# A change to a kernel

A Trainium2 kernel in Tile. Each change is traced through the code before it is run; then its result is given, and at the end why.

## The inputs

From the reference program:

~~~python
D_MODEL = 2048
BATCH = 1
SEQ = 256
DEPTH = 2
N_EVEN = (DEPTH + 1) // 2
N_ODD = DEPTH // 2
N_MEM = 256
ROPE_THETA = 500000.0
ROT_FRAC = 4
EPS = 1e-6
Q_BLOCK = 128
MLA_HEADS = 8
MLA_Q_RANK = 512
MLA_KV_RANK = 256
MLA_NOPE = 128
MLA_ROPE = 64
MLA_V = 128
MOBA_HEADS = 8
MOBA_DH = 128
MOBA_BLOCK = 256
MOBA_TOPK = 3
MOBA_QCHUNK = 32
SWA_HEADS = 16
SWA_KV_HEADS = 2
SWA_DH = 64
SWA_WINDOW = 128
DIL_HEADS = 6
DIL_DH = 128
DIL_PATTERNS = ((128, 1), (512, 4), (2048, 16))
MEM_HEADS = 4
MEM_DH = 128
MEMQ_W = MEM_HEADS * MEM_DH
EVEN_VW = MLA_HEADS * MLA_V + MOBA_HEADS * MOBA_DH + MEMQ_W
EVEN_SPLITS = (MLA_Q_RANK, MLA_KV_RANK, MLA_ROPE, 3 * MOBA_HEADS * MOBA_DH, MEMQ_W, EVEN_VW)
EVEN_IN = sum(EVEN_SPLITS)
ODD_VW = SWA_HEADS * SWA_DH + DIL_HEADS * DIL_DH + MEMQ_W
ODD_SPLITS = ((SWA_HEADS + 2 * SWA_KV_HEADS) * SWA_DH, 3 * DIL_HEADS * DIL_DH, MEMQ_W, ODD_VW)
ODD_IN = sum(ODD_SPLITS)
kernel_name = "hybrid_mla_moba_swa_dilated_memory"
def setup_inputs(seed: int = 0) -> dict:
    key = jax.random.key(seed)
    ks = jax.random.split(key, 20)
    def dense(k, shape):
        return jax.random.normal(k, shape, jnp.float32) * shape[-2] ** -0.5
    def gain(k, shape):
        return 1.0 + 0.02 * jax.random.normal(k, shape, jnp.float32)
    return {
        "x": jax.random.normal(ks[0], (BATCH, SEQ, D_MODEL), jnp.float32),
        "mem": jax.random.normal(ks[1], (BATCH, N_MEM, D_MODEL), jnp.float32),
        "ev_norm_g": gain(ks[2], (N_EVEN, D_MODEL)),
        "ev_w_in": dense(ks[3], (N_EVEN, D_MODEL, EVEN_IN)),
        "ev_q_norm_g": gain(ks[4], (N_EVEN, MLA_Q_RANK)),
        "ev_w_uq": dense(ks[5], (N_EVEN, MLA_Q_RANK, MLA_HEADS * (MLA_NOPE + MLA_ROPE))),
        "ev_kv_norm_g": gain(ks[6], (N_EVEN, MLA_KV_RANK)),
        "ev_w_ukv": dense(ks[7], (N_EVEN, MLA_KV_RANK, MLA_HEADS * (MLA_NOPE + MLA_V))),
        "ev_mem_norm_g": gain(ks[8], (N_EVEN, D_MODEL)),
        "ev_w_mem_kv": dense(ks[9], (N_EVEN, D_MODEL, 2 * MEMQ_W)),
        "ev_w_out": dense(ks[10], (N_EVEN, EVEN_VW, D_MODEL)),
        "od_norm_g": gain(ks[11], (N_ODD, D_MODEL)),
        "od_w_in": dense(ks[12], (N_ODD, D_MODEL, ODD_IN)),
        "od_sinks": 0.5 * jax.random.normal(ks[13], (N_ODD, SWA_HEADS), jnp.float32),
        "od_mem_norm_g": gain(ks[14], (N_ODD, D_MODEL)),
        "od_w_mem_kv": dense(ks[15], (N_ODD, D_MODEL, 2 * MEMQ_W)),
        "od_w_out": dense(ks[16], (N_ODD, ODD_VW, D_MODEL)),
        "final_norm_g": gain(ks[17], (D_MODEL,)),
    }
def setup_inputs(seed=0):
    import zlib
    import numpy as np
    out = dict(_drawn_inputs(seed))
    spreads = {}
    factors = {'ev_norm_g': 8.0,
     'ev_q_norm_g': 8.0,
     'ev_kv_norm_g': 8.0,
     'ev_mem_norm_g': 8.0,
     'od_norm_g': 8.0,
     'od_sinks': 180.256,
     'od_mem_norm_g': 8.0,
     'final_norm_g': 22.65}
    for name, (base, spread) in spreads.items():
        noise = np.random.default_rng([zlib.crc32(name.encode()), seed]).standard_normal(out[name].shape)
        drawn = base * np.exp(spread * noise) if base else spread * noise
        out[name] = __import__('jax').numpy.asarray(drawn.astype(out[name].dtype))
    for name, factor in factors.items():
        out[name] = (out[name] * factor).astype(out[name].dtype)
    return out
~~~

## The kernel

This version passes the check below. Parts that the changes do not touch are left out, as marked.

~~~python
from collections import deque
from contextlib import ExitStack
import numpy as np
import concourse.bass as bass
import concourse.tile as tile
from concourse import mybir
from concourse._compat import with_exitstack
F32 = mybir.dt.float32
F32R = mybir.dt.float32r
AF = mybir.ActivationFunctionType
OP = mybir.AluOpType
PSUM = bass.MemoryType.PSUM
DRAM = bass.MemoryType.DRAM
S = 256
D = 2048
EPS = 1e-6
NEG = -1e30
HB = 4
RB = 4
AHEAD = HB - 1
NQK = 11
NBIG = 4
NSPL = 4
XIN, XSQ, MSQ = 9, 16, 24
LEAD = 32
WCOLS, BCOL = 1088, 24
def _cols(start, n=128):
    return np.arange(start, start + n)
class Grp:
    def __init__(self, kind, parts, order=None):
        self.kind, self.parts = kind, parts
        if kind == "b":
            if order is None:
                (_, cols, kt, _), = parts
                order = [(0, m, k) for m in range(len(cols)) for k in range(kt)]
            self.order = order
            assert len(order) % 8 == 0
            self.sizes = [1024] * (len(order) // 8)
        else:
            self.mat, self.cols, self.kt, self.rows = parts[0]
            self.nc = len(self.cols)
            self.sizes = [2 * self.nc] * (self.kt // 2)
    def pack(self, mats):
        if self.kind == "a":
            w = mats[self.mat] if self.rows is None else mats[self.mat][self.rows]
            w = w[:, self.cols].reshape(self.kt // 2, 2, 128, self.nc)
            return w.transpose(0, 2, 1, 3).reshape(-1)
        out = np.empty((len(self.order), 128, 128), np.float32)
        for i, (mat, cols, kt, rows) in enumerate(self.parts):
            w = mats[mat] if rows is None else mats[mat][rows]
            w = w[:, np.concatenate(cols)].reshape(kt, 128, len(cols), 128)
            at = [j for j, t in enumerate(self.order) if t[0] == i]
            out[at] = w[[self.order[j][2] for j in at], :, [self.order[j][1] for j in at], :]
        return out.reshape(-1, 8, 128, 128).transpose(0, 2, 1, 3).reshape(-1)
# ... lines 55 to 57 left out
def _gate0(kt):
    return _cols(4416 + kt * 128)
def _rows1():
    r = []
    for k in KORD1:
        if k < 8:
            r.append(np.concatenate([_cols(k * 64, 64), _cols((k + 8) * 64, 64)]))
        else:
            r.append(_cols(k * 128))
    return np.concatenate(r)
def _gate1(kt):
    if kt < 8:
        return 4096 + np.concatenate([_cols(kt * 64, 64), _cols((kt + 8) * 64, 64)])
    return 4096 + _cols(kt * 128)
def _plan():
    p = []
    def add(name, kind, mat, cols, kt, rows=None, order=None):
        p.append((name, Grp(kind, [(mat, cols, kt, rows)], order)))
# ... lines 76 to 135 left out
NLAY = 1280
G_EV, G_EVM, G_OD, G_ODM, G_Q, G_KV = 0, 16, 32, 48, 64, 68
def _consts():
    f = np.float32
    def tab(rot):
        inv = (f(1.0) / (f(500000.0) ** (np.arange(0, rot, 2, dtype=f) / f(rot)))).astype(f)
        ang = (np.arange(S, dtype=f)[:, None] * inv[None, :]).astype(f)
        return np.cos(ang).T.astype(f), np.sin(ang).T.astype(f)
# ... lines 144 to 159 left out
    dist = qi - ki
    def blocks(m):
        return np.concatenate([m[0:128, 0:128], m[128:256, 0:256]], axis=1)
    l0[:, 512:896] = blocks(np.where(dist >= 0, f(0), f(NEG)))
    l1 = c[:, C_LAY + NLAY:]
    c16, s16 = tab(16)
    l1[:, 0:256] = 1.0
    for p in range(128):
        r = p % 64
        if r < 16:
            l1[p, 0:256] = c16[r % 8]
            l1[p, 256:512] = -s16[r % 8] if r < 8 else s16[r % 8]
    l1[:, 512:896] = blocks(np.where((dist >= 0) & (dist <= 127), f(0), f(NEG)))
    cnt = ((dist >= 0) & (dist <= 128)).astype(f) + ((dist >= 0) & (dist % 4 == 0)) \
        + ((dist >= 0) & (dist % 16 == 0))
    ln = np.log(np.maximum(cnt, 1.0).astype(np.float64)) * np.sqrt(128.0)
    l1[:, 896:1280] = blocks(np.where(cnt > 0, ln, NEG).astype(f))
    return c
@with_exitstack
def body(ctx, tc, xr, xT, memT, memr, wall, gains, fing, sinks, consts, out):
    nc = tc.nc
    plan = _plan()
    pers = ctx.enter_context(tc.tile_pool(name="pers", bufs=1))
    wp = ctx.enter_context(tc.tile_pool(name="wp", bufs=1))
    work = ctx.enter_context(tc.tile_pool(name="work", bufs=1))
    small = ctx.enter_context(tc.tile_pool(name="small", bufs=1))
    ps = ctx.enter_context(tc.tile_pool(name="ps", bufs=1, space=PSUM))
    dram = ctx.enter_context(tc.tile_pool(name="dram", bufs=1, space=DRAM))
    ctx.enter_context(tc.manual_schedule())
    class Free:
        def __init__(self, name, n, shape, pool=None, dt=F32):
            self.name = name
            self.free = deque((pool or pers).tile(shape, dt, name=f"{name}{i}") for i in range(n))
            self.low = n
        def get(self):
            assert self.free, f"no {self.name} left"
            t = self.free.popleft()
            self.low = min(self.low, len(self.free))
            return t
        def put(self, t):
            self.free.append(t)
    pers.tile([128, LEAD], F32, name="lead")
    bufA = pers.tile([128, 18, 512], F32R, name="bufA")
    bufB = pers.tile([128, 20, 512], F32R, name="bufB")
    cst = small.tile([128, C_LAY], F32, name="cst")
    lay = small.tile([128, NLAY], F32, name="lay")
    gn = small.tile([128, 70], F32, name="gn")
    snk = small.tile([128, 2, 16], F32, name="snk")
    ones = small.tile([128, 128], F32, name="ones")
    warm = small.tile([128, 2], F32, name="warm")
    mhalf = small.tile([128, 2], F32, name="mhalf")
    Rm = small.tile([128, 256], F32, name="Rm")
    rm = small.tile([128, 2], F32, name="rm")
    kpe = [None, bufA[:, 16, :], bufA[:, 17, :]]
    kc = [None, bufB[:, 16, :]]
    vz = small.tile([128, 2, 128], F32, name="vz")
    vzr = bufB[:, 19, :].rearrange("p (a s c) -> p a s c", a=2, s=2)
    qk = Free("qk", NQK, [128, 256])
    big = Free("big", NBIG, [128, 1024])
    vr = Free("vr", 2, [128, 1024], dt=F32R)
    spl = Free("spl", NSPL, [128, 512], dt=F32R)
    osg = qk
    banks = Free("at", 4, [128, 512], ps)
    ident = cst[:, C_ID:C_ID + 128]
    x1d = dram.tile([4, 128, 1024], F32, name="x1d")
    def wtile(tag, n=256, bufs=2):
        return (small if n < 256 else work).tile([128, n], F32, name=tag, tag=tag, bufs=bufs)
    sizes, offs, kinds = [], [], []
    first = {}
    o = 0
    for name, g in plan:
        first[name] = len(sizes)
        for s in g.sizes:
            sizes.append(s)
            kinds.append(g.kind)
            offs.append(o)
            o += 128 * s
    npieces = len(sizes)
    inserts = {}
    for j in range(4):
# ... lines 240 to 254 left out
    for i in range(npieces):
        stream += inserts.get(i, [])
        if i not in early:
            stream.append(("w", i))
    X, XB = {}, {}
    st8 = {"dma": 0, "use": 0, "inflight": 0}
    raws, splits = {}, {}
    def issue(it):
        if it[0] in "we":
            i = it[1]
            n = sizes[i]
            t = wp.tile([128, 1024], F32, name="raw", tag="raw", bufs=RB)
            src = bass.AP(tensor=wall.tensor, offset=wall.offset + offs[i], ap=[[n, 128], [1, n]])
            nc.sync.dma_start(t[:, :n], src)
            raws[it] = t
        elif it[0] in "mq":
            t = wp.tile([128, 1024], F32, name="raw", tag="raw", bufs=RB)
# ... lines 272 to 274 left out
        elif it[0] == "g":
            for h in range(4):
                t = qk.get()
                GF.append(t)
                nc.sync.dma_start(t, bass.AP(tensor=fing.tensor, offset=fing.offset + 256 * (4 * it[1] + h),
                                             ap=[[0, 128], [1, 256]]))
        elif it[0] == "c":
            nc.sync.dma_start(cst, consts[:, 0:C_LAY])
            nc.sync.dma_start(lay, consts[:, C_LAY:C_LAY + NLAY])
            nc.sync.dma_start(snk[:, 0, :], bass.AP(tensor=sinks.tensor, offset=sinks.offset, ap=[[0, 128], [1, 16]]))
        else:
            t = big.get()
            nc.sync.dma_start(t, (None, xr, x1d)[it[1]][it[2]])
            X[it[1], it[2]] = t.rearrange("p (t c) -> p t c", t=2)
            XB[it[1], it[2]] = t
    def dma_ahead():
        while st8["dma"] < len(stream):
            if st8["dma"] == 1:
                nc.sync.dma_start(gn, gains)
            it = stream[st8["dma"]]
            if it[0] in "wemq":
                if st8["inflight"] == RB:
                    return
                st8["inflight"] += 1
            issue(it)
            st8["dma"] += 1
    later = []
    def consume(it, late=False):
        if it[0] in "we":
# ... lines 304 to 309 left out
            else:
                c = BCOL if kinds[i] == "b" else 0
                hi, lo = (wp.tile([128, WCOLS], F32R, name=h, tag=h, bufs=HB)[:, c:c + 1024] for h in ("hi", "lo"))
            nc.scalar.activation(hi[:, :n], raw[:, :n], AF.Copy)
            splits[i] = (hi, lo)
            def sub():
                nc.vector.tensor_tensor(lo[:, :n], raw[:, :n], hi[:, :n].bitcast(F32), op=OP.subtract)
                st8["inflight"] -= 1
                dma_ahead()
# ... lines 319 to 322 left out
        elif it[0] == "m":
# ... lines 324 to 326 left out
            for k in range(4):
                kt = 4 * j + k
                m = raw[:, 256 * k:256 * (k + 1)]
                g = gn[:, gc + kt:gc + kt + 1]
                nc.scalar.activation(dst[:, kt, 0:256], m, AF.Copy, scale=g)
                nc.vector.scalar_tensor_tensor(dst[:, kt, 256:512], m, g, dst[:, kt, 0:256].bitcast(F32),
                                               op0=OP.mult, op1=OP.subtract)
# ... lines 334 to 341 left out
    GF, nsq = [], [0, 0]
    def ensure(n, late=False):
        n = min(n, npieces)
        while n not in splits and st8["use"] < len(stream) and (n < npieces):
            it = stream[st8["use"]]
            consume(it, late and it == ("w", n))
            st8["use"] += 1
            dma_ahead()
    def sumsq(acc, src, first):
        if first:
            nc.scalar.activation(acc, src, AF.Square)
        else:
            n = src.shape[-1]
            t = wtile("sq", 512, 1)
            nc.scalar.activation(t[:, 0:n], src, AF.Square)
            nc.vector.tensor_tensor(acc, acc, t[:, 0:n], op=OP.add)
    active, queue = [], deque()
    ctl = {"i": 0, "gap": 0, "pace": 5, "max": 4, "heads": 0}
    def launch(g):
        active.append(g)
    def head(g):
        ctl["heads"] += 1
        yield from g
        ctl["heads"] -= 1
    def run_bg():
        ctl["gap"] += 1
        if queue and ctl["heads"] < ctl["max"] and ctl["gap"] >= ctl["pace"]:
            active.append(head(queue.popleft()))
            ctl["gap"] = 0
        for g in list(active):
            try:
                next(g)
            except StopIteration:
                active.remove(g)
    mmring = deque()
    def mmtile():
        if len(mmring) == 4:
            mmring.popleft()["force"]()
        mmring.append({})
        return ps.tile([128, 512], F32, name="mm", tag="mm", bufs=4), mmring[-1]
    def g_evac(slots, evac):
        it = evac()
        left = [1]
        def force():
            if left:
                left.clear()
                for _ in it:
                    pass
        for r in slots:
            r["force"] = force
        yield
        while left:
            try:
                next(it)
# ... lines 396 to 399 left out
    def step(halves):
        i = ctl["i"]
        ensure(i)
        done = []
        halves(*splits[i], 0, done)
        while later:
            later.pop(0)()
        for g in done:
# ... lines 408 to 411 left out
        del splits[i]
        ensure(i + AHEAD, True)
        for g in done:
            launch(g)
        run_bg()
        ctl["i"] = i + 1
    pos = {"g": 0}
    def run(name, xv, evac):
# ... lines 420 to 423 left out
        if g.kind == "b":
# ... lines 425 to 427 left out
            def piece(chunk):
                def mm(hi, lo, half, done):
                    for s, (u, m, kt) in list(enumerate(chunk))[4 * half:4 * half + 4]:
# ... lines 431 to 435 left out
                        c = slice(128 * s, 128 * s + 128)
                        nc.tensor.matmul(p, hi[:, c], x, start=kt == 0, stop=False, skip_group_check=True)
                        nc.tensor.matmul(p[:, 0:256], lo[:, c], x[:, 0:256], start=False,
                                         stop=last, skip_group_check=True)
# ... lines 440 to 444 left out
        else:
            n = g.nc
            def piece(k0):
                def mm(hi, lo, half, done):
# ... lines 449 to 454 left out
                    for t in range(2):
                        p = cur[t][0][:, 0:n]
                        xh = x[:, 128 * t:128 * t + 128]
                        xl = x[:, 256 + 128 * t:256 + 128 * t + 128]
                        nc.tensor.matmul(p, xh, hi[:, w], start=kt == 0, stop=False, skip_group_check=True)
                        nc.tensor.matmul(p, xh, lo[:, w], start=False, stop=False, skip_group_check=True)
                        nc.tensor.matmul(p, xl, hi[:, w], start=False, stop=kt == g.kt - 1,
                                         skip_group_check=True)
                    if kt == g.kt - 1:
                        done.append(g_evac([cur[0][1], cur[1][1]], lambda: evac(0, [cur[0][0], cur[1][0]])))
# ... lines 465 to 467 left out
    def fold(p, o, R=None):
        t = wtile("tmp", bufs=2)
        nc.scalar.activation(t, p[:, 256:512], AF.Copy)
        yield
        nc.vector.tensor_tensor(o, p[:, 0:256], t, op=OP.add)
        if R is not None:
            nc.vector.tensor_tensor(o, o, R, op=OP.mult)
    def split(src, dst):
        hi, lo = (dst[:, 0], dst[:, 1]) if len(dst.shape) == 3 else (dst[:, 0:256], dst[:, 256:512])
        nc.scalar.activation(hi, src, AF.Copy)
        yield
        nc.vector.tensor_tensor(lo, src, hi.bitcast(F32), op=OP.subtract)
    SH16 = [(i + 16) % 32 for i in range(32)]
    SH8 = [i ^ 8 if i < 16 else i for i in range(32)]
    def rope(t, cs, sn, n, mask):
        sw = wtile("rope", bufs=1)
        nc.vector.stream_shuffle(sw[0:n], t[0:n], mask)
        nc.gpsimd.tensor_tensor(t[0:n], t[0:n], cs[0:n], op=OP.mult)
        nc.gpsimd.tensor_tensor(sw[0:n], sw[0:n], sn[0:n], op=OP.mult)
        def add():
            yield
            nc.vector.tensor_tensor(t[0:n], t[0:n], sw[0:n], op=OP.add)
        launch(add())
    def rope32(t):
        rope(t, cst[:, C_R32C:C_R32C + 256], cst[:, C_R32S:C_R32S + 256], 32, SH16)
    def rope_l(t, mask):
        rope(t, lay[:, 0:256], lay[:, 256:512], 128, mask)
    def rsqrt(s, n, r, w=2):
        nc.vector.tensor_scalar(s[:, 0:w], s[:, 0:w], 1.0 / n, EPS, op0=OP.mult, op1=OP.add)
        nc.gpsimd.tensor_tensor(s[:, 2:2 + w], s[:, 0:w], mhalf[:, 0:w], op=OP.pow)
        yield
        nc.vector.tensor_tensor(s[:, 4:4 + w], s[:, 2:2 + w], s[:, 2:2 + w], op=OP.mult)
        nc.vector.tensor_tensor(s[:, 4:4 + w], s[:, 4:4 + w], s[:, 0:w], op=OP.mult)
        nc.vector.tensor_scalar(s[:, 4:4 + w], s[:, 4:4 + w], -0.5, 1.5, op0=OP.mult, op1=OP.add)
        nc.vector.tensor_tensor(r, s[:, 4:4 + w], s[:, 2:2 + w], op=OP.mult)
    def g_bcast(col, pb, R):
        rb = wtile("rb", 256, 1)
        for t in range(2):
            nc.vector.tensor_scalar(rb[:, 128 * t:128 * t + 128], ones, col[:, t:t + 1], None, op0=OP.mult)
        yield
        yield
        yield
        for t in range(2):
            nc.tensor.matmul(pb[:, 128 * t:128 * t + 128], rb[:, 128 * t:128 * t + 128], ident,
                             start=True, stop=True)
        yield
        nc.scalar.activation(R, pb[:, 0:256], AF.Copy)
        banks.put(pb)
    def g_rms(acc, n, R):
        while not banks.free:
            yield
        pc = banks.get()
        for t in range(2):
            for h in range(2):
                nc.tensor.matmul(pc[:, t:t + 1], acc[:, 256 * h + 128 * t:256 * h + 128 * t + 128], ones[:, 0:1],
                                 start=h == 0, stop=h == 1)
        s = wtile("st", 8, 8)
        yield
        nc.vector.tensor_tensor(s[:, 0:2], pc[:, 0:2], rx, op=OP.mult)
        nc.vector.tensor_tensor(s[:, 0:2], s[:, 0:2], rx, op=OP.mult)
        yield from rsqrt(s, n, s[:, 6:8])
        nc.vector.tensor_tensor(s[:, 6:8], s[:, 6:8], rx, op=OP.mult)
        yield from g_bcast(s[:, 6:8], pc, R)
    def g_rows(u, acc, n, col, R):
        while nsq[u] < 4:
            yield
        yield
        yield from g_rstd(acc, col, n)
        yield
        while not banks.free:
            yield
        yield from g_bcast(col, banks.get(), R)
    def scaled_split(t, gcol, R, dst):
        g = gn[:, gcol:gcol + 1]
        nc.gpsimd.tensor_tensor(t, t, R, op=OP.mult)
        yield
        nc.scalar.activation(dst[:, 0:256], t, AF.Copy, scale=g)
        yield
        nc.vector.scalar_tensor_tensor(dst[:, 256:512], t, g, dst[:, 0:256].bitcast(F32),
                                       op0=OP.mult, op1=OP.subtract)
    def rowsq(src, acc):
        nc.scalar.activation(wtile("sq", 512, 1), src, AF.Square, accum_out=acc)
    def g_rstd(ss, r, n):
        s = wtile("st", 8, 8)
        nc.vector.tensor_reduce(s[:, 0:2], ss[:, :, 0:4], axis=mybir.AxisListType.X, op=OP.add)
        yield from rsqrt(s, n, r)
    def g_xnorm(xi, r, dst, flag):
        def quarter(j):
            xn = X.pop((xi, j))
            for t in range(2):
                nc.vector.tensor_scalar(xn[:, t, :], xn[:, t, :], r[:, t:t + 1], None, op0=OP.mult)
            for _ in range(4):
                yield
            while len(banks.free) < 2:
                yield
            bs = [banks.get(), banks.get()]
            for h in range(2):
                for k in range(2):
                    for t in range(2):
                        c = 256 * h + 128 * k
                        nc.tensor.transpose(bs[h][:, 256 * k + 128 * t:256 * k + 128 * t + 128],
                                            xn[:, t, c:c + 128], ident)
            big.put(XB.pop((xi, j)))
            yield
            for h in range(3):
                for k in range(2):
                    kt = 4 * j + 2 * h + k
                    if h < 2:
                        nc.scalar.activation(dst[:, kt, 0:256], bs[h][:, 256 * k:256 * k + 256], AF.Copy,
                                             scale=gn[:, G_OD + kt:G_OD + kt + 1])
                    if h > 0:
                        kt -= 2
                        nc.vector.scalar_tensor_tensor(
                            dst[:, kt, 256:512], bs[h - 1][:, 256 * k:256 * k + 256], gn[:, G_OD + kt:G_OD + kt + 1],
                            dst[:, kt, 0:256].bitcast(F32), op0=OP.mult, op1=OP.subtract)
                        flag.append(kt)
                if h > 0:
                    banks.put(bs[h - 1])
                if h < 2:
                    yield
        for j in range(4):
            launch(quarter(j))
            for _ in range(5):
                yield
    Y, SG, OT = {}, {}, {}
    def put_y(kt, y):
        dst, done = Y["buf"][:, kt, :], Y["done"]
        yield from split(y, dst)
        done.add(kt)
    def g_finish(kt, po):
        if kt in SG:
            sg = SG.pop(kt)
            y = wtile("y", bufs=1)
            nc.vector.tensor_tensor(y, po[:, 0:256], sg, op=OP.mult)
            osg.put(sg)
            banks.put(po)
            yield
            yield from put_y(kt, y)
        else:
            t = osg.get()
            nc.scalar.activation(t, po[:, 0:256], AF.Copy)
            banks.put(po)
            OT[kt] = t
    def g_gate(kt, gf):
        yield
        e = wtile("e", bufs=2)
        nc.scalar.activation(e, gf, AF.Tanh, scale=0.5)
        nc.scalar.activation(e, e, AF.Copy, bias=0.5, scale=0.5)
        yield
        if kt in OT:
            o_ = OT.pop(kt)
            nc.gpsimd.tensor_tensor(gf, gf, o_, op=OP.mult)
            y = wtile("y", bufs=1)
            nc.vector.tensor_tensor(y, gf, e, op=OP.mult)
            osg.put(o_)
            yield
            yield from put_y(kt, y)
        else:
            t = osg.get()
            nc.gpsimd.tensor_tensor(t, gf, e, op=OP.mult)
            SG[kt] = t
    def gate_evac(kts, R=None):
        def evac(m, p):
            gf = wtile("gf", bufs=2)
            yield from fold(p, gf, R)
            launch(g_gate(kts[m], gf))
        return evac
    CUTS3 = (slice(0, 128), slice(128, 384))
    CUTS2 = (slice(0, 256), slice(256, 512))
    def g_softmax(sc, cuts, mask, scale, sink, out):
        P = wtile("P", 512, 4)
        s = wtile("st", 8, 8)
        out.append(P)
        if mask is None:
            nc.vector.tensor_reduce(s[:, 0:2], sc.rearrange("p (t k) -> p t k", t=2),
                                    axis=mybir.AxisListType.X, op=OP.max)
        else:
            for t, c in enumerate(cuts):
                nc.vector.tensor_tensor_reduce(P[:, c], sc[:, c], mask[:, c], 1.0, -3.0e38, OP.add, OP.max,
                                               s[:, t:t + 1])
        if sink is None:
            nc.vector.tensor_scalar(s[:, 2:4], s[:, 0:2], -scale, None, op0=OP.mult)
        else:
            nc.vector.tensor_scalar(s[:, 2:4], s[:, 0:2], -scale, snk[:, 1, sink:sink + 1],
                                    op0=OP.mult, op1=OP.min)
        yield
        src = sc if mask is None else P
        for t, c in enumerate(cuts):
            nc.scalar.activation(P[:, c], src[:, c], AF.Exp, bias=s[:, 2 + t:3 + t], scale=scale,
                                 accum_out=s[:, 4 + t:5 + t])
        if sink is not None:
            nc.scalar.activation(s[:, 6:8], s[:, 2:4], AF.Exp, bias=snk[:, 0, sink:sink + 1])
        yield
        if sink is not None:
            nc.vector.tensor_tensor(s[:, 4:6], s[:, 4:6], s[:, 6:8], op=OP.add)
        nc.vector.reciprocal(s[:, 6:8], s[:, 4:6])
        yield
        c0, c1 = cuts
        nc.scalar.activation(P[:, c1], P[:, c1], AF.Copy, scale=s[:, 7:8])
        nc.vector.tensor_scalar(P[:, c0], P[:, c0], s[:, 6:7], None, op0=OP.mult)
        yield
        yield
        yield
    def g_transposed(P, pt, blocks, out):
        for dst, b in enumerate(blocks):
            nc.tensor.transpose(pt[:, 128 * dst:128 * dst + 128], P[:, 128 * b:128 * b + 128], ident)
        T = work.tile([128, 512], F32R, name="PT", tag="PT", bufs=2)
        n = 128 * len(blocks)
        if n == 512:
            while not spl.free:
                yield
            hi, lo = T, spl.get()
            out.append((hi, lo))
        else:
            hi, lo = T[:, 0:256], T[:, 256:512]
            out.append((hi, lo, P[:, 256:n]))
        m = hi.shape[-1]
        yield
        nc.scalar.activation(hi, pt[:, 0:m], AF.Copy)
        if m < n:
            nc.scalar.activation(P[:, m:n], pt[:, m:n], AF.Copy)
        yield
        nc.vector.tensor_tensor(lo, pt[:, 0:m], hi.bitcast(F32), op=OP.subtract)
        yield
        yield
    def g_split(raws, out):
        while len(spl.free) < len(raws):
            yield
        gs = []
        for t, r, c in raws:
            u = spl.get()
            out.append(u)
            gs.append(split(t[r, c:256], u.rearrange("p (s c) -> p s c", s=2)[r, :, c:256]))
        for g in gs:
            next(g)
        yield
        for g in gs:
            next(g, None)
        yield
        yield
    def mm3(o, q, k, q0, first=True, last=True):
        for i, (a, b) in enumerate(((0, 0), (0, 256), (256, 0))):
            nc.tensor.matmul(o, q[:, a + q0:a + q0 + 128], k[:, b:b + 256], start=first and i == 0,
                             stop=last and i == 2, skip_group_check=True)
    def mm1(o, q, k, first=True, last=True):
        nc.tensor.matmul(o, q[:, 0:128], k[:, 0:128], start=first, stop=last, skip_group_check=True)
    def pv3(po, v, T, st, sp):
        for i, (a, b) in enumerate(((0, 0), (0, 1), (1, 0))):
            nc.tensor.matmul(po, v[a], T[b], start=st and i == 0, stop=sp and i == 2, skip_group_check=True)
    def pv_causal(po, v, T, st=True, sp=True):
        pv3(po[:, 0:256], v[0:2], T[0:2], st, False)
        nc.tensor.matmul(po[:, 128:256], v[2], T[2], start=False, stop=sp, skip_group_check=True)
    class Val:
        def __init__(self, n, mem=False, u=None):
            self.n, self.ready, self.given = n, True, u is not None
            self.us = [u] if self.given else [vr.get() for _ in range(1 + mem)]
            self.parts = [(u[:, 0:512], u[:, 512:1024]) for u in self.us]
            self.second = None if mem else big.get()
        def head(self, c):
            c = slice(c, c + 128)
            return [v[:, c] for v in (*self.parts[0], self.second)]
        def both(self, c, t):
            return [v[:, c:c + 128] for v in self.parts[t]]
        def drop(self):
            self.n -= 1
            if self.n == 0:
                if not self.given:
                    for u in self.us:
                        vr.put(u)
                if self.second is not None:
                    big.put(self.second)
    ALL = slice(0, 128)
    def g_causal(kt, raws, pe, V, vo, mask, scale, free):
        R = []
        yield from g_split([(t, r, (128, 0, 128)[i]) for i, (t, r) in enumerate(raws)], R)
        while not banks.free:
            yield
        b = banks.get()
        mm1(b[:, 0:128], raws[0][0], raws[1][0], True, pe is None)
        if pe is not None:
            mm1(b[:, 0:128], raws[2][0], pe[0], False, True)
        mm3(b[:, 128:384], R[0], R[1], 128, True, pe is None)
        if pe is not None:
            mm3(b[:, 128:384], R[2], pe[1], 128, False, True)
        for t in R:
            spl.put(t)
        for t in free:
            qk.put(t)
        yield
        P, T = [], []
        yield from g_softmax(b, CUTS3, mask, scale, None, P)
        yield from g_transposed(P[0], b, (0, 1, 2), T)
        pv_causal(b, V.head(vo), T[0])
        V.drop()
        yield
        yield from g_finish(kt, b)
    def g_swa(j, q, kc, scale):
        B, P, T, R = [], [], [], []
        yield from g_split([(q, ALL, 128)], R)
        while len(banks.free) < 2:
            yield
        for s in range(2):
            B.append(banks.get())
        rows = slice(0, 64), slice(64, 128)
        for s, r in enumerate(rows):
            mm1(B[s][:, 0:128], q[r], kc[0][r])
        for s, r in enumerate(rows):
            mm3(B[s][:, 128:384], R[0][r], kc[1][r], 128)
        spl.put(R[0])
        qk.put(q)
        yield
        gs = [g_softmax(B[s], CUTS3, lay[:, 512:896], scale, j + 8 * s, P) for s in range(2)]
        for _ in range(6):
            for g in gs:
                next(g)
            yield
        gs = [g_transposed(P[s], B[s], (0, 1, 2), T) for s in range(2)]
        for _ in range(4):
            for g in gs:
                next(g)
            yield
        for s in range(2):
            pv_causal(B[0], (vzr[:, 0, s], vzr[:, 1, s], vz[:, s]), T[s], s == 0, s == 1)
        banks.put(B[1])
        yield
        yield from g_finish(j, B[0])
    def g_mem(kt, q, k, V, vo, layer1=False):
        lag = 0 if V.ready else 2 * (kt - 16)
        while not V.ready:
            yield
        for _ in range(lag):
            yield
        R = []
        yield from g_split([(q, ALL, 0), (k, ALL, 0)], R)
        qk.put(q)
        if layer1:
            qk.put(k)
        else:
            km_drop()
        while not banks.free:
            yield
        b = banks.get()
        for t in range(2):
            mm3(b[:, 256 * t:256 * t + 256], R[0], R[1], 128 * t)
        for t in R:
            spl.put(t)
        yield
        P, T = [], []
        yield from g_softmax(b, CUTS2, None, 128.0 ** -0.5, None, P)
        yield from g_transposed(P[0], b, (0, 2, 1, 3), T)
        for h in range(2):
            pv3(b[:, 0:256], V.both(vo, h), [t[:, 256 * h:256 * h + 256] for t in T[0]], h == 0, h == 1)
        spl.put(T[0][1])
        V.drop()
        yield
        yield from g_finish(kt, b)
    def after(n, g):
        for _ in range(n):
            yield
        yield from g
    def v_evac(V, c0=0, n=512, r=None):
        def evac(m, cur):
            src = [p[:, c0:c0 + n] for p in cur]
            hi, lo = (v[:, 0:n] for v in V.parts[0])
            for o, t in ((hi, 0), (V.second[:, 0:n], 1)):
                if r is None:
                    nc.scalar.activation(o, src[t], AF.Copy)
                else:
                    nc.scalar.activation(o, src[t], AF.Copy, scale=r[:, t:t + 1])
            yield
            if r is None:
# ... lines 839 to 842 left out
    def vm_split(V, src):
        for t in range(2):
            nc.scalar.activation(V.parts[t][0], src[t], AF.Copy, scale=rm[:, t:t + 1])
        yield
        for t in range(2):
            hi, lo = V.parts[t]
            nc.vector.scalar_tensor_tensor(lo, src[t], rm[:, t:t + 1], hi.bitcast(F32), op0=OP.mult, op1=OP.subtract)
    nc.vector.memset(ones, 1.0)
    nc.scalar.activation(warm, ones[:, 0:2], AF.Exp)
    nc.gpsimd.memset(mhalf, -0.5)
    nc.gpsimd.memset(vz, 0.0)
    for i in range(2):
        nc.gpsimd.memset(kpe[1 + i][64 - 64 * i:128 - 64 * i].bitcast(F32), 0.0)
    dma_ahead()
    def xv(buf):
        return lambda kt: buf[:, kt, :]
    def nv(buf, flag):
        def x(kt):
            while kt not in flag:
                run_bg()
            return buf[:, kt, :]
        return x
    KM = [None] * 4
    KB = [big.get()]
    def km_evac(m, p):
        KM[m] = KB[0][:, 256 * m:256 * m + 256]
        yield from fold(p, KM[m])
    def km_drop():
        KB.append(None)
        if len(KB) == 5:
            big.put(KB[0])
    ss = small.tile([128, 2, 5], F32, name="ss")
    ssm = small.tile([128, 2, 4], F32, name="ssm")
    Rx = small.tile([128, 256], F32, name="Rx")
    Rc = small.tile([128, 256], F32, name="Rc")
    rx = small.tile([128, 2], F32, name="rx")
    QM = [None] * 4
    rflag = []
    def g_r0():
        yield from g_rows(0, ss, D, rx, Rx)
        rflag.append(1)
    def g_m0():
        yield from g_rows(1, ssm, D, rm, Rm)
        while len(VM) < 2:
            yield
        for h in range(4):
# ... lines 889 to 896 left out
    VM = []
    def vm0_evac(m, cur):
        t = big.get()
        for i in range(2):
            nc.scalar.activation(t[:, 512 * i:512 * i + 512], cur[i], AF.Copy)
        yield
        VM.append(Val(4, True))
        VM[0].ready = False
        VM.append(t)
    launch(g_r0())
    launch(g_m0())
    for _ in range(2):
# ... lines 909 to 913 left out
    def qm0_evac(m, p):
        QM[m] = qk.get()
        yield from fold(p, QM[m])
        launch(g_q0(m))
    def g_q0(m):
        while not rflag:
            yield
        yield
        nc.vector.tensor_tensor(QM[m], QM[m], Rx, op=OP.mult)
        queue.append(after(3, g_mem(YM + m, QM[m], KM[m], VM[0], 128 * m)))
    def qm_evac(m, p):
        QM[m] = qk.get()
        yield from fold(p, QM[m])
        queue.append(after(3, g_mem(YM + m, QM[m], KM[m], VM[0], 128 * m, True)))
    Y["buf"], Y["done"] = bufB, set()
    YM = 16
    run("qm0", xv(bufA), qm0_evac)
    CR = [None] * 6
# ... lines 932 to 934 left out
        for _ in range(3):
# ... lines 936 to 939 left out
        gs = [scaled_split(CR[m], gc + i, Rc, bufB[:, 8 + m, :]) for i, m in enumerate(ms)]
# ... lines 941 to 947 left out
    HALF = slice(0, 64), slice(64, 128)
    def g_kpe(t):
        gs = [split(t[r], kpe[1 + i][r]) for i, r in enumerate(HALF)]
        for g in gs:
            next(g)
        yield
        for g in gs:
            next(g, None)
        yield
        nc.scalar.activation(t[HALF[1], 128:256], t[HALF[1], 0:128], AF.Copy)
        for i, r in enumerate(HALF):
            nc.gpsimd.memset(t[HALF[1 - i], 128 * i:128 * i + 128], 0.0)
# ... lines 960 to 982 left out
    QN, QR, KN = [None] * 8, [None] * 4, [None] * 8
    causal = lay[:, 512:896]
    def mla_group(g):
        V = Val(4)
        h0 = 4 * g
        run(f"ukvv{g}", ckv, v_evac(V))
        def kn(m, p):
            KN[h0 + m] = qk.get()
            yield from fold(p, KN[h0 + m])
# ... lines 992 to 1012 left out
    for g in range(2):
        V = Val(4)
        run(f"bv{g}", xv(bufA), v_evac(V, r=rx))
        KH = {}
        def kq_evac(base, V=V, KH=KH):
            def evac(m, p):
                h = base + m // 2
                t = qk.get()
                yield from fold(p, t, Rx)
                rope32(t)
                KH[m] = t
                if m % 2:
                    queue.append(after(3, g_causal(8 + h, [(t, ALL), (KH[m - 1], ALL)], None, V, 128 * (h % 4), causal,
                                                   128.0 ** -0.5, [t, KH[m - 1]])))
            return evac
        run(f"bqk{g}", xv(bufA), kq_evac(4 * g))
    run("gC0", xv(bufA), gate_evac(range(8, 16), Rx))
    def yv(order):
        buf, done = Y["buf"], Y["done"]
        def x(k):
            kt = order[k]
            while kt not in done:
                run_bg()
            return buf[:, kt, :]
        return x
    def wo_evac(xi, j):
        def evac(m, cur):
            x = X[xi, j]
            for t in range(2):
                nc.vector.tensor_tensor(x[:, t, :], cur[t], x[:, t, :], op=OP.add)
            yield
            for t in range(2):
                rowsq(x[:, t, :], ss[:, t, j:j + 1])
            if xi == 1:
                nc.sync.dma_start(x1d[j], XB[xi, j])
            else:
                for t in range(2):
                    final_gain(x[:, t, :], x[:, t, :], j)
        return evac
    def final_gain(o, x, j):
        for h in range(2):
            c = slice(256 * h, 256 * h + 256)
            nc.gpsimd.tensor_tensor(o[:, c], x[:, c], GF[2 * j + h], op=OP.mult)
# ... lines 1056 to 1061 left out
    def g_x1():
        yield
        yield
        yield from g_rstd(ss, rx, D)
        yield from g_xnorm(1, rx, bufB, x1flag)
    launch(g_x1())
    def km1_evac(m, p):
        KM[m] = qk.get()
        yield from fold(p, KM[m])
        yield
        nc.vector.tensor_tensor(KM[m], KM[m], Rm, op=OP.mult)
    run("mk1", xv(bufA), km1_evac)
    VM[:] = [Val(4, True)]
    run("mv1", xv(bufA), lambda m, cur: vm_split(VM[0], cur))
    Y["buf"], Y["done"] = bufA, set()
    YM = 14
    run("qm1", nv(bufB, x1flag), qm_evac)
    V0 = Val(3, u=bufB[:, 17:19, :].rearrange("p a b -> p (a b)"))
    v0_evac = v_evac(V0, 128, 384)
    nc.scalar.activation(bufB[:, 19, :], cst[:, 0:512], AF.Copy, scale=0.0)
    def v1a_evac(m, cur):
        yield from v0_evac(m, cur)
        for s in range(2):
            c = slice(64 * s, 64 * s + 64)
            nc.vector.tensor_copy(vz[:, s, c], cur[1][:, c])
            nc.vector.tensor_copy(vzr[:, 0, s, c], cur[0][:, c])
            nc.vector.tensor_tensor(vzr[:, 1, s, c], cur[0][:, c], vzr[:, 0, s, c].bitcast(F32), op=OP.subtract)
    run("v1a", xv(bufB), v1a_evac)
    def kc_evac(m, p):
        t = kc[0] = qk.get()
        yield from fold(p, t)
        rope_l(t, SH8)
        launch(after(3, split(t, kc[1])))
    def qc_evac(j):
        def evac(m, p):
            t = qk.get()
            yield from fold(p, t)
            rope_l(t, SH8)
            queue.append(after(3, g_swa(j, t, kc, 64.0 ** -0.5)))
        return evac
# ... lines 1102 to 1108 left out
    KD = {}
    def d_evac(h):
        def evac(m, p):
            t = qk.get()
            yield from fold(p, t)
            rope32(t)
            KD[m] = t
            if m % 2:
                queue.append(after(3, g_causal(8 + h, [(t, ALL), (KD[m - 1], ALL)], None, V0 if h < 3 else V1,
                                               128 * (h % 3), lay[:, 896:1280], 128.0 ** -0.5,
                                               [t, KD[m - 1]])))
        return evac
    for h in range(6):
        run(f"d{h}", xv(bufB), d_evac(h))
        if h < 3:
            run(f"g1{8 + h}", xv(bufB), gate_evac([4 + h]))
    qk.put(kc[0])
    run("gC1", xv(bufB), gate_evac((7, 8, 9, 10, 11, 12, 13)))
    for j in range(3):
        run(f"wo1{j}", yv(KORD1), wo_evac(2, j))
    def g_last(t, p, lag):
        for _ in range(lag):
            yield
        x = X[2, 3][:, t, :]
        s = wtile("st", 8, 8)
        q = wtile("P", 512, 4)
        lo, hi = slice(0, 256), slice(256, 512)
        for c in (lo, hi):
            nc.vector.tensor_tensor(x[:, c], p[:, c], x[:, c], op=OP.add)
        nc.scalar.activation(q[:, lo], x[:, lo], AF.Square, accum_out=ss[:, t, 3:4])
        nc.vector.tensor_tensor_reduce(q[:, hi], x[:, hi], x[:, hi], 1.0, 0.0, OP.mult, OP.add, ss[:, t, 4:5])
        nc.vector.tensor_reduce(s[:, 0:1], ss[:, t, :], axis=mybir.AxisListType.X, op=OP.add)
        yield
        a, b, u = s[:, 0:1], s[:, 1:2], s[:, 2:3]
        nc.vector.tensor_scalar(a, a, 1.0 / D, EPS, op0=OP.mult, op1=OP.add)
        nc.gpsimd.tensor_tensor(b, a, mhalf[:, 0:1], op=OP.pow)
        yield
        nc.vector.scalar_tensor_tensor(u, b, a, b, op0=OP.mult, op1=OP.mult)
        nc.vector.tensor_scalar(u, u, -0.5, 1.5, op0=OP.mult, op1=OP.add)
        r = rx[:, t:t + 1]
        nc.vector.tensor_tensor(r, u, b, op=OP.mult)
        yield
        def leave(j, c, e):
            o = X[2, j][:, t, c]
            if j == 3:
                for h in range(c.start // 256, c.stop // 256):
                    k = slice(256 * h, 256 * h + 256)
                    nc.vector.scalar_tensor_tensor(x[:, k], x[:, k], r, GF[6 + h], op0=OP.mult, op1=OP.mult)
            elif e is nc.scalar:
                nc.scalar.activation(o, o, AF.Copy, scale=r)
            else:
                nc.vector.tensor_scalar(o, o, r, None, op0=OP.mult)
            (nc.sync if e is nc.vector else nc.scalar).dma_start(
                out[j][:, 512 * t + c.start:512 * t + c.stop], o)
# ... lines 1163 to 1168 left out
    y1 = yv(KORD1)
    n = len(plan[-1][1].sizes)
    for t in range(2):
        p, slot = mmtile()
        slot["force"] = lambda: None
        for i in range(n):
            ensure(npieces - n + i)
            hi, lo = splits[npieces - n + i]
            for h in range(2):
# ... lines 1178 to 1180 left out
                xl = x[:, 256 + 128 * t:256 + 128 * t + 128]
                nc.tensor.matmul(p, xh, hi[:, w], start=i + h == 0, stop=False, skip_group_check=True)
                nc.tensor.matmul(p, xh, lo[:, w], start=False, stop=False, skip_group_check=True)
                nc.tensor.matmul(p, xl, hi[:, w], start=False, stop=i + h == n, skip_group_check=True)
                while later:
                    later.pop(0)()
                if h:
                    ensure(npieces - n + i + AHEAD, True)
                run_bg()
        if t == 0:
            launch(g_last(0, p, 2))
    while active:
        run_bg()
    for _ in g_last(1, p, 0):
        pass
def _t_layout(a):
    return np.ascontiguousarray(a.T.reshape(4, 4, 128, S).transpose(0, 2, 1, 3).reshape(4, 128, 4 * S))
def _row_layout(a):
    return np.ascontiguousarray(a.reshape(2, 128, 4, 512).transpose(2, 1, 0, 3).reshape(4, 128, 1024))
def kernel(**inputs):
# ... lines 1201 to 1220 left out
    args = [nc.dram_tensor("in_" + k, v.shape, mybir.dt.from_np(v.dtype), kind="ExternalInput").ap()
            for k, v in arrays.items()]
    args.append(nc.dram_tensor("out", (4, 128, 4 * S), F32, kind="ExternalOutput").ap())
# ... lines 1224 to 1229 left out
~~~

## The check

Each version is built for the chip and then run in the instruction-level simulator with its race detector on. The run must end, and the outputs must be finite and agree with the reference within bounds. A version can fail by a data race, a semaphore race, a deadlock, NaN or inf, wrong values, a read of memory that it has not written, or a refusal by the build. The simulator fills memory that was never written with NaN and refuses most reads of bytes that still belong to an earlier tile. Tile gives a tile its slot at its first write; tiles of one tag take their slots in the order in which the code first writes them, while other ready work may be reordered; a deadlock over slots is found when the kernel is built.

## Change 1, to the kernel above

~~~diff
--- before.py
+++ after.py
@@ -18,11 +18,12 @@
 HB = 4
 RB = 4
 AHEAD = HB - 1
-NQK = 11
+NQK = 17
 NBIG = 4
 NSPL = 4
 XIN, XSQ, MSQ = 9, 16, 24
 LEAD = 32
+WAIT = 10
 WCOLS, BCOL = 1088, 24
 def _cols(start, n=128):
     return np.arange(start, start + n)
@@ -356,14 +357,23 @@
             nc.scalar.activation(t[:, 0:n], src, AF.Square)
             nc.vector.tensor_tensor(acc, acc, t[:, 0:n], op=OP.add)
     active, queue = [], deque()
-    ctl = {"i": 0, "gap": 0, "pace": 5, "max": 4, "heads": 0}
+    ctl = {"i": 0, "gap": 0, "pace": 5, "max": 4, "heads": 0, "tick": 0, "meet": -1}
     def launch(g):
         active.append(g)
     def head(g):
         ctl["heads"] += 1
         yield from g
         ctl["heads"] -= 1
+    def g_call():
+        ctl["meet"] = ctl["tick"] + 1
+        yield
+    def g_meet():
+        for _ in range(WAIT):
+            if ctl["meet"] == ctl["tick"]:
+                return
+            yield
     def run_bg():
+        ctl["tick"] += 1
         ctl["gap"] += 1
         if queue and ctl["heads"] < ctl["max"] and ctl["gap"] >= ctl["pace"]:
             active.append(head(queue.popleft()))
@@ -743,6 +753,7 @@
         while not banks.free:
             yield
         b = banks.get()
+        yield from g_call()
         mm1(b[:, 0:128], raws[0][0], raws[1][0], True, pe is None)
         if pe is not None:
             mm1(b[:, 0:128], raws[2][0], pe[0], False, True)
@@ -756,7 +767,9 @@
         yield
         P, T = [], []
         yield from g_softmax(b, CUTS3, mask, scale, None, P)
+        yield from g_meet()
         yield from g_transposed(P[0], b, (0, 1, 2), T)
+        yield from g_meet()
         pv_causal(b, V.head(vo), T[0])
         V.drop()
         yield
@@ -768,6 +781,7 @@
             yield
         for s in range(2):
             B.append(banks.get())
+        yield from g_call()
         rows = slice(0, 64), slice(64, 128)
         for s, r in enumerate(rows):
             mm1(B[s][:, 0:128], q[r], kc[0][r])
@@ -781,13 +795,16 @@
             for g in gs:
                 next(g)
             yield
+        yield from g_meet()
         gs = [g_transposed(P[s], B[s], (0, 1, 2), T) for s in range(2)]
         for _ in range(4):
             for g in gs:
                 next(g)
             yield
         for s in range(2):
-            pv_causal(B[0], (vzr[:, 0, s], vzr[:, 1, s], vz[:, s]), T[s], s == 0, s == 1)
+            pv3(B[0][:, 0:256], (vzr[:, 0, s], vzr[:, 1, s]), T[s][0:2], s == 0, False)
+        for s in range(2):
+            nc.tensor.matmul(B[0][:, 128:256], vz[:, s], T[s][2], start=False, stop=s == 1, skip_group_check=True)
         banks.put(B[1])
         yield
         yield from g_finish(j, B[0])
~~~

### Trace

1. Hunks in order.
   - `NQK = 17`: six more `[128, 256]` fp32 tiles in `pers`. `WAIT = 10` is a Python constant.
   - `ctl` gains `tick` and `meet`. `g_call` and `g_meet` are trace-time generators that emit no instruction, and `run_bg` counts ticks.
   - `g_causal`: one yield after `banks.get()`, and a meeting before and after `g_transposed`. This stretches the lives of tags `P` (4 slots), `PT` (2 slots), one bank and `V`.
   - `g_swa`: one yield after its two banks and a meeting before the transposes. The PV matmuls into `B[0]` are regrouped: both `pv3` calls first, then both `vz` products.

2. PV regrouping. Does a start flag clear something needed?
   - The order is now s=0 `pv3` with `start` on its first matmul over columns 0:256, then s=1 `pv3` without start, then two matmuls on columns 128:256 without start.
   - The Trainium skill's PSUM page says that a `first_mm` matmul clears bits over the bank, and that later ones add where the bit is set. Only one start exists and it comes first, so all terms add.
   - `T[s][2]` is `P[:, 256:n]`, copied by ACT before the generators return, and it is the same operand as before. The sum is unchanged.

3. Do the generators behave?
   - `g_call` sets `meet` to `tick + 1` and yields once. The caller resumes on that next tick and issues its scores.
   - A waiter sees `meet == tick` on the same tick, or gives up after 10 yields.
   - In `g_swa` the fixed loops `range(6)` and `range(4)` drive only `g_softmax` and `g_transposed`, whose yield counts are unchanged. No StopIteration escapes, because `g_softmax` yields six times and `g_transposed` four times.

4. Can longer lives of `P` in `g_swa` make a fifth tile wait on an instruction queued behind it?
   - Head A writes `P` at tick s. Its softmax ends at s+5 and the meeting begins at s+6. A third head C writing its `P` before A's PV would close a cycle through the DVE queue.
   - C needs two banks of the four in `Free("at", 4, ...)`, and A and B hold all four. A returns `B[1]` at its PV and `B[0]` in `g_finish`.
   - C therefore scores after A's last read of `P`. With no call, A times out at s+16, reads `PT` for PV at s+20 and frees its banks by s+21. B, at least five ticks behind, times out at s+21 or later and writes `PT` at s+22 or later. The slots are free in both tags.

5. `PT` in `g_causal`, which now holds one slot through the second meeting.
   - With heads five ticks apart, scores fall at s-1, s+4, s+9 and s+14. A transposes at s+9, writes `PT` at s+10 and issues PV at s+14. B transposes at s+14 and writes `PT` at s+15. At most two are live.
   - At the tail, with the last call at s+9: A's PV is at s+23, B writes `PT` at s+22, and C writes at s+27 after A is done. That closes too.
   - `P` takes one slot per head and `max` is 4, so four slots suffice. Irregular spacing leaves a residual doubt, since part of `mla_group` is left out.

6. Does the SBUF total still fit? Bytes per partition, `pers`:
   - `lead` 128, `bufA` 18·2048 = 36864, `bufB` 20·2048 = 40960.
   - `qk` 17·1024 = 17408, `big` 16384, `vr` 8192, `spl` 8192.
   - Sum 128128.

7. `wp`: `raw` 4·4096 = 16384; `hi` and `lo` 2·4·1088·4 = 34816. Sum 51200, running total 179328.

8. `work`: `tmp` 2048, `sq` 2048, `rope` 1024, `rb` 1024, `y` 1024, `e` 2048, `gf` 2048, `P` 8192, `PT` 4096. Sum 23552, running total 202880.

9. `small`:
   - `cst` holds `ident` (128 columns) and two 256-column tables, so about 640 columns or 2560 bytes. `C_LAY` itself is in a left-out line.
   - `lay` is 5120. `Rm`, `Rx`, `Rc` and `vz` are 4·1024 = 4096. `ones` is 512.
   - `gn` 288, `snk` 128, `st` 256, and the tiny tiles about 224 with padding.
   - Sum about 13184, total about 216064.

10. Compare with the limit.
    - The Trainium skill's SBUF page gives 224 KiB active and about 208 KiB usable after the 16 KiB descriptor scratch, which is 212992 bytes.
    - With `NQK = 11` the total is 216064 - 6144 = 209920, which fits with about 3 KiB left and agrees with the passing kernel.
    - With 17 it is over by about 3072. Taking `cst` at only 512 columns gives 215552, still over. Hidden tiles could only add.
    - The parts of `kernel` that set up the builder are left out, so a smaller scratch cannot be excluded. With all 224 KiB the total would fit.

11. Does another refusal stand near? `assert self.free` in `Free.get` guards `qk`. Slower heads keep queued pairs longer, and the six extra tiles serve that. The exact peak depends on left-out runs.

12. Weighing. The matmul regrouping and the meetings trace clean in the regular schedule. A slot cycle in `PT` under odd spacing stays possible. The fault ranked first is the space sum: six more 1 KiB tiles against about 3 KiB of room. The forecast is that the build refuses the kernel for lack of SBUF. The main doubt is whether the unseen setup keeps the 16 KiB scratch.

Verdict before the run: the build refuses it (chance of passing: 37 in 100).

### Result

The version deadlocked.

~~~text
DeadlockException: Deadlock detected!
Tile y_2271 (needed by I-2272, InstTensorTensor from kernel.py::611) is waiting for a slot of tag 'y' (without tag= or offset=, a tile's tag is its name) of pool 'work' (bufs=1); all of that tag's slots are held by y_2269.
Tile raw_2311 (needed by I-2312, InstDMACopy from kernel.py::269) is waiting for a slot of tag 'raw' (without tag= or offset=, a tile's tag is its name) of pool 'wp' (bufs=4); all of that tag's slots are held by raw_2128, raw_2180, raw_2221, raw_2267.
Tile mm_2334 (needed by I-2335, InstMatmult from kernel.py::447) is waiting for a slot of tag 'mm' (without tag= or offset=, a tile's tag is its name) of pool 'ps' (bufs=4); all of that tag's slots are held by mm_2196, mm_2215, mm_2261, mm_2284.
If the tiles on a line above must be live at the same time, raise bufs= for their tag or give some of them another tag.
  line 1241, in kernel: with tile.TileContext(nc) as tc:
~~~

## Trying a fix

Tile y_2271, needed by a DVE multiply at line 611 in `g_finish`, waits for the one `y` slot, held by y_2269. The raw and mm lines likely follow from the stalled DVE. A `y` is free only after `put_y`'s DVE subtract two ticks later, queued behind the waiting multiply. The `g_meet` lines set this off: one call can release several heads. With a full queue and `max` 4, heads started at ticks 0, 5, 10, 15, 26, 37 bring the third and fourth out of the first meeting at 33 and of the second at 44; both finish at 45. A repair can let finishes coincide. In `g_finish`, `sg` is already owned and can hold the product, so neither space nor waiting is needed; delaying `g_gate` instead would hold `gf` and `e`.

~~~diff
--- before.py
+++ after.py
@@ -608,10 +608,9 @@
         if kt in SG:
             sg = SG.pop(kt)
-            y = wtile("y", bufs=1)
-            nc.vector.tensor_tensor(y, po[:, 0:256], sg, op=OP.mult)
+            nc.vector.tensor_tensor(sg, po[:, 0:256], sg, op=OP.mult)
+            banks.put(po)
+            yield
+            yield from put_y(kt, sg)
             osg.put(sg)
-            banks.put(po)
-            yield
-            yield from put_y(kt, y)
         else:
             t = osg.get()
~~~

Each finishing head now multiplies in its own `qk` tile, so heads that finish together share no slot, and only gates use `y`. The tile returns after its last reader is traced. New risk: each such head keeps a `qk` tile two ticks longer, which could trip `assert self.free`, though 17 tiles leave more room. The space total stays as it was and may still be too large; `PT` under irregular calls could be a hidden second deadlock. Passing is somewhat likelier than not. Chance of passing: 62 in 100.

The patched version passed the check.

The run confirms that with `g_finish` off tag `y` the check passes; the patched version was not run on a chip. The patch cures the fault, keeping every meeting. It gives up an early return: `sg` goes back to `qk` two ticks later. The tick example, which supposes a full queue, is not shown by the run. The messages do not name the writer of `y_2269`, which may have been another finish or a gate in `g_gate`; the patch parts both pairs. `g_gate` still takes `y` from one slot, so gates that write `y` less than two ticks apart deserve the same care.

## Why change 1 failed

The deciding rule is that of `tc.manual_schedule()`, which the body enters: each engine issues its instructions in the order in which the code writes them. Under it a write without a slot blocks the later work of its VectorE queue, including the read that would free the slot. No printed line guarded `y` before the change; likely the start spacing of at least five ticks, with no meeting, kept finishes apart.

On a chip. The build stops while the instructions are being ordered, so no program exists and nothing reaches a chip.

The trace in hindsight. Steps 4 and 5 followed only `P`, `PT` and the banks. No step visited `y = wtile("y", bufs=1)`, although step 8 counted its 1024 bytes. Step 5's own times showed the risk: after its tail, B sits in its second meeting from s+25 to s+35 and C from s+30. A call landing near s+31 issues both PVs on one tick and, where `kt in SG` holds for both, both `y` writes on the next.

The forecast of step 12 was false: the build reported waits for slots and named no lack of space. The patched version keeps `NQK = 17` and every tag that steps 6 to 9 counted, and it passes, so the overrun of about 3072 bytes in step 10 is refuted, either in its sum or in its limit. The suspected `PT` cycle showed in neither run.

To carry over. When a change delays or aligns interleaved generators, recheck every tag whose tile is written before a `yield` and read after it, and of which more than `bufs` tiles may then be live, including tags in unchanged helpers such as `g_finish`. Under `tc.manual_schedule()` the build deadlocks where the read that would free a slot stands, directly or through other queues, behind the write that waits for that slot.
